# A change to a kernel

A Trainium2 kernel in raw Bass. Each change is traced through the code before it is run; then its result is given, and at the end why.

## The inputs

From the reference program:

~~~python
D_MODEL = 1024
BATCH = 1
SEQ = 2048
DEPTH = 2
DEC_BATCH = 8
DEC_SEQ = 1
PAST_LEN = 4096
PAGE_SIZE = 128
A_WIDTH = D_MODEL // 2
A_GROUPS = 4
A_GROUP_DIM = A_WIDTH // A_GROUPS
CHUNK = 128
B_WIDTH = D_MODEL // 2
B_BLOCKS = 8
B_BLOCK_DIM = B_WIDTH // B_BLOCKS
CONV_W = 4
LRU_C = 8.0
C_HEADS = 16
C_HEAD_DIM = D_MODEL // C_HEADS
C_WIDTH = C_HEADS * C_HEAD_DIM
Q_BLOCK = 128
ATTN_SCALE = C_HEAD_DIM ** -0.5
IN0 = 3 * A_WIDTH + 2 * B_WIDTH
IN1 = 4 * C_WIDTH + C_HEADS
EPS = 1e-6
kernel_name = "hybrid_gmlp_rglru_fox_step"
_drawn_inputs = setup_inputs
def setup_inputs(seed: int = 0) -> dict:
    key = jax.random.key(seed)
    ks = jax.random.split(key, 32)
    n_pages = PAST_LEN // PAGE_SIZE
    used = DEC_BATCH * n_pages
    n_pool = used + max(1, used // 4)
    nrm = lambda k, shape, scale: jax.random.normal(k, shape, jnp.float32) * scale
    page_table = jax.random.permutation(ks[0], n_pool)[:used].reshape(DEC_BATCH, n_pages).astype(jnp.int32)
    a0 = jax.random.uniform(ks[1], (B_WIDTH,), jnp.float32, 0.9, 0.999)
    return {
        "x_prompt": nrm(ks[2], (BATCH, SEQ, D_MODEL), 1.0),
        "x_sample": nrm(ks[3], (DEC_BATCH, DEC_SEQ, D_MODEL), 1.0),
        "state_lru_conv": nrm(ks[4], (DEC_BATCH, CONV_W - 1, B_WIDTH), 1.0),
        "state_lru_h": nrm(ks[5], (DEC_BATCH, B_WIDTH), 0.5),
        "cache_k": nrm(ks[6], (n_pool, PAGE_SIZE, C_HEADS, C_HEAD_DIM), 1.0),
        "cache_v": nrm(ks[7], (n_pool, PAGE_SIZE, C_HEADS, C_HEAD_DIM), 1.0),
        "cache_logf": jax.nn.log_sigmoid(3.0 + nrm(ks[8], (n_pool, PAGE_SIZE, C_HEADS), 1.0)),
        "page_table": page_table,
        "norm0_g": 1.0 + nrm(ks[9], (D_MODEL,), 0.02),
        "w_in0": nrm(ks[10], (D_MODEL, IN0), D_MODEL ** -0.5),
        "gmlp_v_g": 1.0 + nrm(ks[11], (A_GROUPS, A_GROUP_DIM), 0.02),
        "gmlp_w_s": nrm(ks[12], (A_GROUPS, CHUNK, CHUNK), CHUNK ** -0.5),
        "gmlp_b_s": 1.0 + nrm(ks[13], (A_GROUPS, CHUNK), 0.02),
        "lru_conv_w": nrm(ks[14], (CONV_W, B_WIDTH), CONV_W ** -0.5),
        "lru_conv_b": nrm(ks[15], (B_WIDTH,), 0.02),
        "lru_w_r": nrm(ks[16], (B_BLOCKS, B_BLOCK_DIM, B_BLOCK_DIM), B_BLOCK_DIM ** -0.5),
        "lru_b_r": nrm(ks[17], (B_BLOCKS, B_BLOCK_DIM), 0.02),
        "lru_w_i": nrm(ks[18], (B_BLOCKS, B_BLOCK_DIM, B_BLOCK_DIM), B_BLOCK_DIM ** -0.5),
        "lru_b_i": nrm(ks[19], (B_BLOCKS, B_BLOCK_DIM), 0.02),
        "lru_lambda": jnp.log(a0) - jnp.log1p(-a0),
        "w_out0": nrm(ks[20], (A_WIDTH + B_WIDTH, D_MODEL), (A_WIDTH + B_WIDTH) ** -0.5),
        "norm1_g": 1.0 + nrm(ks[21], (D_MODEL,), 0.02),
        "w_in1": nrm(ks[22], (D_MODEL, IN1), D_MODEL ** -0.5),
        "fox_b_f": 3.0 + nrm(ks[23], (C_HEADS,), 0.1),
        "q_norm_g": 1.0 + nrm(ks[24], (C_HEAD_DIM,), 0.02),
        "k_norm_g": 1.0 + nrm(ks[25], (C_HEAD_DIM,), 0.02),
        "w_out1": nrm(ks[26], (C_WIDTH, D_MODEL), C_WIDTH ** -0.5),
    }
def setup_inputs(seed=0):
    import zlib
    import numpy as np
    out = dict(_drawn_inputs(seed))
    spreads = {}
    factors = {'gmlp_v_g': 2.724,
     'gmlp_b_s': 8.0,
     'lru_b_r': 8.0,
     'lru_b_i': 6.424,
     'norm1_g': 2.727,
     'q_norm_g': 8.0,
     'k_norm_g': 2.872}
    for name, (base, spread) in spreads.items():
        noise = np.random.default_rng([zlib.crc32(name.encode()), seed]).standard_normal(out[name].shape)
        drawn = base * np.exp(spread * noise) if base else spread * noise
        out[name] = __import__('jax').numpy.asarray(drawn.astype(out[name].dtype))
    for name, factor in factors.items():
        out[name] = (out[name] * factor).astype(out[name].dtype)
    return out
~~~

## The kernel

This version passes the check below. Parts that the changes do not touch are left out, as marked.

~~~python
import concourse.bass as bass
from concourse import mybir
from contextlib import ExitStack
F32 = mybir.dt.float32
F32R = mybir.dt.float32r
U32 = mybir.dt.uint32
I32 = mybir.dt.int32
ACT = mybir.ActivationFunctionType
ALU = mybir.AluOpType
AX = mybir.AxisListType
ds = bass.ds
P = 128
EPS = 1e-6
LRU_C = 8.0
NEG = -1.0e30
class Shapes:
    def __init__(s, a):
        _, s.T, s.D = a["x_prompt"].shape
        s.B = a["x_sample"].shape[0]
        s.KB = s.D // P
        s.AW = s.D // 2
        s.G = s.AW // P
        s.H, s.HD = a["cache_k"].shape[2], a["cache_k"].shape[3]
        s.POOL = a["cache_k"].shape[0]
        s.PG = a["page_table"].shape[1]
        s.NT = s.T // P
        s.TS = s.T + s.B
        s.NCH = -(-s.TS // 512)
        s.CW = -(-s.TS // (2 * s.NCH)) * 2
        s.TP = s.NCH * s.CW
        s.NQ = s.NT // 4
        s.PAIRS = s.H // 2
        s.TAPS = a["lru_conv_w"].shape[0]
        s.SB = min(s.B * s.PG, P) // s.PG
        s.GP = s.SB * s.PG
        s.PX = s.PG + 1
        assert s.NT % 8 == 0 and s.B == s.PAIRS and s.NT % 4 == 0 and s.PG % 8 == 0 and s.HD * 2 == P and s.B % s.SB == 0
class Stage:
    def __init__(s, nc, ctx, name):
        s.nc, s.ctx, s.name, s.used = nc, ctx, name, []
        ctx.callback(s.end)
    def end(s):
        if s.used:
            s.nc.clear_and_free_semaphores(s.used)
            s.nc.all_engine_barrier()
    def sb(s, n, shape, dt=F32):
        return s.ctx.enter_context(s.nc.sbuf_tensor(f"{s.name}_{n}", shape, dt))
    def ps(s, n, shape):
        return s.ctx.enter_context(s.nc.psum_tensor(f"{s.name}_{n}", shape, F32))
    def sem(s, n):
        s.used.append(s.nc.alloc_semaphore(name=f"{s.name}_{n}"))
        return s.used[-1]
    def sems(s, names):
        return [s.sem(n) for n in names.split()]
def split3(nc, out, lhs, rhs, k, nk):
    nc.tensor.matmul(out, lhs[0], rhs[0], start=(k == 0), stop=False)
    nc.tensor.matmul(out, lhs[0], rhs[1], start=False, stop=False)
    return nc.tensor.matmul(out, lhs[1], rhs[0], start=False, stop=(k == nk - 1))
def front(nc, z, a, C, xh, xl, raw):
    TILES = [(n, P, n * P) for n in range(z.NT)] + [(z.NT, z.B, z.T)]
    N = len(TILES)
    NX = 4
    with ExitStack() as ctx:
        S = Stage(nc, ctx, "f0")
        xt = S.sb("x", [P, NX, z.D])
        gb = S.sb("gb", [P, z.D])
        sq = S.sb("sq", [P, z.D])
        st = S.sb("st", [P, NX, 3])
        xn = S.sb("xn", [P, 2, z.D])
        ws = S.sb("ws", [P, z.G, P])
        stw = S.sb("stw", [3 * z.B, z.AW])
        sh = S.sb("sh", [z.B, z.AW])
        w00 = S.sb("w00", [z.B, z.G])
        lam = S.sb("lam", [P, z.G])
        t1 = S.sb("t1", [P, z.G])
        tp = S.ps("tp", [P, 2, z.KB, P])
        pt = [S.ps(f"pt{x}", [P, 512]) for x in range(2)]
        px = S.ps("px", [P, 512])
        x_in = [S.sem(f"x_in{x}") for x in range(NX)]
        (g_in, sqd, stdd, rcd, xnd, trd, hid, lod, padded) = S.sems("g_in squared std rstd xn turned hi lo padded")
        (loaded, filled, picked, cturned, copied, wmask, lnd, cdv) = S.sems(
            "consts_loaded filled ident_made consts_turned wst_copied wst_masked ln_done consts_made")
        raw_in = S.sem("weight_in")
        loads = [
            (ws[:], a["gmlp_w_s"].rearrange("g t s -> t g s")),
            (stw[:], a["state_lru_conv"].rearrange("b k c -> (b k) c")),
            (sh[:], a["state_lru_h"]),
            (lam[:], a["lru_lambda"].rearrange("(g p) -> p g", p=P)),
            (C.gv[:], a["gmlp_v_g"].rearrange("g d -> (g d)").partition_broadcast(P)),
            (C.bs[:], a["gmlp_b_s"].rearrange("g d -> (g d)").partition_broadcast(P)),
            (C.convb[:], a["lru_conv_b"].rearrange("(g p) -> p g", p=P)),
            (C.br[:], a["lru_b_r"].rearrange("(g x) j -> (x j) g", x=2)),
            (C.bi[:], a["lru_b_i"].rearrange("(g x) j -> (x j) g", x=2)),
            (C.bf[:], a["fox_b_f"].rearrange("(h o) -> h o", o=1)),
        ] + [(w00[b:b + 1, :], a["gmlp_w_s"][:, 0, 0:1].rearrange("g o -> o g")) for b in range(z.B)] \
          + [(C.convw[:, :, k], a["lru_conv_w"][k].rearrange("(g p) -> p g", p=P)) for k in range(z.TAPS)] \
          + [(C.qg[x * z.HD:(x + 1) * z.HD, :], a["q_norm_g"].rearrange("(d o) -> d o", o=1)) for x in range(2)] \
          + [(C.kg[x * z.HD:(x + 1) * z.HD, :], a["k_norm_g"].rearrange("(d o) -> d o", o=1)) for x in range(2)]
        CONSTS_AT, LAMBDA_AT = 8, 10
        block = ctx.enter_context(nc.Block())
        @block.sync
        def _(sp):
            def load(n, rows, col):
                if n >= NX:
                    sp.wait_ge(xnd, n - NX + 1)
                src = a["x_prompt"][0, ds(col, rows), :] if rows == P else a["x_sample"][:, 0, :]
                sp.dma_start(xt[0:rows, n % NX, :], src).then_inc(x_in[n % NX], 16)
            load(*TILES[0])
            sp.dma_start(gb[:], a["norm0_g"].partition_broadcast(P)).then_inc(g_in, 16)
            for n in range(1, N):
                load(*TILES[n])
            sp.dma_start(raw[:], a["w_in0"][:, ds(z.AW, P)].rearrange("(k p) n -> p k n", p=P)).then_inc(raw_in, 16)
            sp.wait_ge(loaded, 16 * len(loads))
            sp.wait_ge(raw_in, 16)
        @block.gpsimd
        def _(pool):
            fills = [(C.ident, 0.0), (C.onescol, 1.0), (C.eps, EPS)]
            for t, v in fills:
                nc.gpsimd.memset(t[:], v).then_inc(filled, 1)
            pool.wait_ge(filled, len(fills))
            nc.gpsimd.affine_select(out=C.ident[:], in_=C.ident[:], compare_op=ALU.not_equal, fill=1.0, base=0,
                                    pattern=[[-1, P]], channel_multiplier=1).then_inc(picked, 1)
            for to, part in loads:
                pool.dma_start(to, part).then_inc(loaded, 16)
            if z.TP > z.TS:
                nc.gpsimd.memset(xh[:, :, z.TS:z.TP].bitcast(F32), 0.0).then_inc(padded, 1)
# ... lines 127 to 130 left out
            nc.gpsimd.affine_select(out=C.wst[:], in_=C.wst[:], compare_op=ALU.is_ge, fill=0.0, base=0,
                                    pattern=[[0, z.G], [1, P]], channel_multiplier=-1).then_inc(wmask, 1)
# ... lines 133 to 225 left out
def out0(nc, z, a, C, D, xh, xl):
# ... lines 227 to 232 left out
    with ExitStack() as ctx:
        S = Stage(nc, ctx, "o0")
# ... lines 235 to 247 left out
        w_in = [S.sem(f"weight_in{x}") for x in range(RS)]
        m_in, x_in, x_st = S.sems("m_in0 m_in1"), S.sems("x_in0 x_in1"), S.sems("x_st0 x_st1")
        block = ctx.enter_context(nc.Block())
# ... lines 251 to 397 left out
def layer0(nc, z, a, C, xh, xl, raw, mixed, out):
    TILES = 5
    cols = [z.AW, 0, 2 * z.AW, 3 * z.AW, 4 * z.AW]
    T, TS, TP, CW, NCH = z.T, z.TS, z.TP, z.CW, z.NCH
    WW = TP + z.TAPS - 1
    with ExitStack() as ctx:
        S = Stage(nc, ctx, "l0")
        wh = S.sb("wh", [P, 2, z.KB, P], F32R)
        wl = S.sb("wl", [P, 2, z.KB, P], F32R)
        W = [S.sb(f"w{x}", [P, WW if x == 3 else TP]) for x in range(5)]
# ... lines 408 to 421 left out
        block = ctx.enter_context(nc.Block())
# ... lines 423 to 692 left out
def project1(nc, z, a, C, xh, xl, D, out):
    T, B, HD = z.T, z.B, z.HD
# ... lines 695 to 709 left out
    def low_no(n):
        return count("qk", n)
# ... lines 712 to 733 left out
    with ExitStack() as ctx:
        S = Stage(nc, ctx, "p1")
        W = S.sb("w", [P, 2, 2, z.KB, CWD], F32R)
# ... lines 737 to 767 left out
        hst, lst, rst = S.sems("hi_stored0 hi_stored1"), S.sems("lo_stored0 lo_stored1"), S.sems("rows_stored0 rows_stored1")
# ... lines 769 to 772 left out
        block = ctx.enter_context(nc.Block())
# ... lines 774 to 786 left out
        def _(sp):
# ... lines 788 to 835 left out
            for x in range(2):
                sp.wait_ge(scst[x], 16 * (B // 2))
                sp.wait_ge(hst[x], 16 * (count("qkg", N) // 2))
                sp.wait_ge(lst[x], 16 * (count("qk", N) // 2))
# ... lines 840 to 851 left out
        def _(pe):
# ... lines 853 to 895 left out
            def unit(n):
# ... lines 897 to 899 left out
                if n >= 4:
                    if UNITS[n - 4][2] in "qk":
                        pe.wait_ge(qfree, count("qk", n - 3))
# ... lines 903 to 956 left out
        def _(act):
# ... lines 958 to 999 left out
            def store_lo(n):
# ... lines 1001 to 1005 left out
                act.dma_start(dst[CWD * i:CWD * i + CWD, CWD * u:CWD * u + CWD].rearrange("(f p) t -> p f t", p=P),
                              lo_t[:, y % 2].bitcast(F32)).then_inc(lst[y % 2], 16)
# ... lines 1008 to 1016 left out
            def sample_part(n):
                c, u, kind = UNITS[n]
                i = CHUNKS[c][1]
                base = sampled_steps(c)
                if kind == "k":
                    if u == 1:
                        act.wait_ge(schain, base + 6)
                        nc.scalar.activation(srs[:, 0:HC], srs[:, 0:HC], ACT.Sqrt, scale=1.0 / HD, bias=C.eps[0:B]).then_inc(srooted, 1)
                    elif u == 4:
                        act.wait_ge(schain, base + 9)
                        act.dma_start(out["k_sample"][:, 0, HC * i:HC * i + HC, :].rearrange("b h d -> b (h d)"), srow[:, 0]).then_inc(sst[0], 16)
                elif kind == "v" and u == 1:
                    act.wait_ge(schain, base + 4)
                    act.dma_start(out["v_sample"][:, 0, HC * i:HC * i + HC, :].rearrange("b h d -> b (h d)"), srow[:, 1]).then_inc(sst[1], 16)
                elif kind == "g" and u == 1:
                    act.wait_ge(schain, base + 4)
# ... lines 1033 to 1052 left out
            for n in range(N):
                c, u, kind = UNITS[n]
                if n >= 3 and UNITS[n - 3][2] in "qk":
# ... lines 1056 to 1059 left out
                if kind in "qk":
# ... lines 1061 to 1069 left out
                if kind in "qk":
# ... lines 1071 to 1089 left out
        def _(dve):
            def four(dst, width, sem, base):
                for g in range(4):
                    if g:
                        dve.wait_ge(sem, base + g)
                        nc.vector.tensor_tensor(dst, sm[32 * g:32 * g + B, 0:width], dst, ALU.add).then_inc(sem, 1)
                    else:
                        nc.vector.tensor_copy(dst, sm[0:B, 0:width]).then_inc(sem, 1)
# ... lines 1098 to 1149 left out
            def lo(n):
                x, y = turn_no(n), low_no(n)
                dve.wait_ge(hid, x + 1)
                dve.wait_ge(lst[y % 2], 16 * (y // 2))
# ... lines 1154 to 1204 left out
            for n in range(N):
                c, u, kind = UNITS[n]
                if kind in "qk":
# ... lines 1208 to 1210 left out
                if n >= 2 and UNITS[n - 2][2] in "qk":
                    lo(n - 2)
                if kind in "qk":
# ... lines 1214 to 1246 left out
def past(nc, z, a, C, out):
    with ExitStack() as ctx:
        S = Stage(nc, ctx, "pa")
# ... lines 1250 to 1260 left out
        block = ctx.enter_context(nc.Block())
# ... lines 1262 to 1268 left out
        def _(pool):
# ... lines 1270 to 1273 left out
            nc.gpsimd.affine_select(out=later[:], in_=later[:], compare_op=ALU.is_gt, fill=0.0, base=0,
                                    pattern=[[-1, z.GP]], channel_multiplier=1).then_inc(made, 1)
            pool.wait_ge(made, 4)
            lv = later[:].rearrange("q (b g) -> q b g", g=z.PG)
            nc.gpsimd.affine_select(out=lv, in_=lv, compare_op=ALU.is_ge, fill=0.0, base=z.PG - 1,
                                    pattern=[[z.PG, z.SB], [0, z.PG]], channel_multiplier=-1).then_inc(made, 1)
# ... lines 1280 to 1332 left out
def attention(nc, z, a, C, D, out):
    T, TS, B, H, HD, PG, PX = z.T, z.TS, z.B, z.H, z.HD, z.PG, z.PX
    NC = T // 512
# ... lines 1336 to 1341 left out
    RW = 8
    LEAD = 22
    NA = 6
    G = 4
# ... lines 1346 to 1349 left out
    def width(n):
        u = max(x for x in range(NC * (n // HB), NC * (n // HB) + NC) if first_step(x) <= n)
        kb = n - first_step(u)
        return 512 - P * max(0, kb - 4 * (u % NC))
    def first_odd(u):
        return 0 if u % NC else P
    def schedule():
# ... lines 1357 to 1362 left out
        for b in range(B):
            for w, x in zip(tail, at):
                side.setdefault(span * b + x, []).append((*w, b))
        loads = {}
        for h in range(1, H):
            start = first_step(NC * (h - 1))
            for x, later in enumerate((2, 4, 4, 8, 14, 18, 22, 26)):
                loads.setdefault(start + later, []).append(("LD", h, x))
            loads.setdefault(start + 11, []).append(("LV", h))
        later = {}
        seq, done, ring, turn_at, pending = [], 0, 0, {}, []
        def maximum():
            nonlocal done, ring
            v, j, seg = todo[done]
            seq.append(("M", v, j, seg, done, ring))
            done += 1
            ring += 1
            if done == len(todo) or todo[done][0] != v:
                seq.append(("MN", v))
                return v
        def turn(v):
            nonlocal ring
            seq.append(("MR", v, ring))
            ring += 1
        def weigh(p):
            u, kb, n = p
            seq.append(("PV", u, kb, n))
            if kb == blocks(u) - G:
                seq.append(("OE", u))
        def sums(h):
            nonlocal ring
            seq.append(("LS", h, ring))
# ... lines 1395 to 1400 left out
        for u in range(U):
            for kb in range(blocks(u)):
# ... lines 1403 to 1405 left out
                for w in later.pop(n, []):
                    if w[0] == "LS":
                        sums(w[1])
                    else:
                        seq.append(w)
                seq.append(("QK", u, kb, n))
                for _ in range(min(2, min(len(todo), n + 1 + LEAD) - done)):
                    v = maximum()
                    if v is not None:
                        turn_at.setdefault(n + 3, []).append(v)
                if kb % G == G - 1:
                    pending.append((u, kb - G + 1, n - G + 1))
                if pending and pending[0][2] + G - 1 <= n - 2:
                    p = pending.pop(0)
                    weigh(p)
                    if p[1] == blocks(p[0]) - G:
                        later.setdefault(n + 4, []).append(("OF", p[0]))
                        if p[0] % NC == NC - 1:
                            later.setdefault(n + 5, []).append(("LS", p[0] // NC))
                seq += side.pop(n, [])
                n += 1
        for n in sorted(later):
            seq += later[n]
        for p in pending:
            weigh(p)
        seq.append(("OF", U - 1))
        sums(H - 1)
        assert n == N and done == len(todo) and not turn_at and not loads and not side
        return seq
    SEQ = schedule()
    RING = [w for w in SEQ if w[0] in ("M", "MR", "LS")]
    with ExitStack() as ctx:
        S = Stage(nc, ctx, "at")
        Q1 = [S.sb(f"q1_{s}", [P, T], F32R) for s in range(2)]
        Q2 = [S.sb(f"q2_{s}", [P, T], F32R) for s in range(2)]
        K1 = [S.sb(f"k1_{s}", [P, T], F32R) for s in range(2)]
        K2 = [S.sb(f"k2_{s}", [P, T], F32R) for s in range(2)]
        KM = [S.sb(f"km_{s}", [P, T], F32R) for s in range(2)]
        V = [S.sb(f"v_{s}", [P, z.NT, HD]) for s in range(2)]
        SG = [S.sb(f"sg_{s}", [HD, 512]) for s in range(2)]
        W = [S.sb(f"w_{x}", [P, 512]) for x in range(RW)]
        acc = [S.sb(f"acc_{x}", [P, 512]) for x in range(NA)]
        ot = [S.sb(f"ot_{x}", [HD, 512]) for x in range(2)]
        og = [S.sb(f"og_{x}", [HD, 512]) for x in range(2)]
        lt = S.sb("lt", [P, 512])
        ones32 = S.sb("ones32", [P, 32])
        mx = S.sb("mx", [P, 2, 4, NC])
        mneg = S.sb("mneg", [P, 2, 4])
        maskf = S.sb("maskf", [P, P])
        maskr = S.sb("maskr", [P, P], F32R)
        identr = S.sb("identr", [P, P], F32R)
        ones = S.sb("ones", [H, B])
        pt = S.sb("pt", [1, B * PG], I32)
        vp = S.sb("vp", [P, 2, 4, z.D])
        sc = S.sb("sc", [P, H * PG])
        sn = S.sb("sn", [P, B, H])
        sd = S.sb("sd", [P, H, PX])
        sw = S.sb("sw", [P, PX, 32])
        smx = S.sb("smx", [P, H])
        smh = S.sb("smh", [H, 1])
        smd = S.sb("smd", [H, H])
        onesh = S.sb("onesh", [H, P])
        l4 = S.sb("l4", [P, 4, 32])
        rl = S.sb("rl", [P, 2])
        headmask = S.sb("headmask", [P, z.D])
        cm = S.sb("cm", [P, z.D])
        atts = S.sb("atts", [P, z.KB, B])
        sgs = S.sb("sgs", [P, z.KB, B])
        MX = [S.ps(f"mx{x}", [P, 512]) for x in range(2)]
        ST = [S.ps(f"st{x}", [P, 512]) for x in range(2)]
        O = [S.ps(f"o{x}", [P, 512]) for x in range(2)]
        CV = S.ps("cv", [P, 2, 512])
        (mdone, mread, mnd, mrd, rowd, qk, ex, accd, pv, otd, osum, oadd, onesd, lsm, lsd) = S.sems(
            "max_product max_read max_neg max_turned max_row scores exps weights_added summed left_upper out_summed"
            " out_gated ones_set sums_product sums_read")
        (pt_in, vnew_in, sc_in, sn_in, snz, sdd, smaxd, sall, ssub, sexp, ssum, sl4, slmm, srcp, vdone, vmask, vatt, vcopy, made,
         masked, sgs_in, fin, fst, sl1, rlw, dvm, sdiag, sspread, smhd) = S.sems(
            "table_in vnew_in scores_in new_scores_in new_scores_zeroed decayed smax sall ssub sexp ssum sl4 slsum srcp vpages vmasked"
            " vatt vcopied made masked sgs_in final fstored sl1 rl_bounded masks_rounded sdiag sspread smhd")
        ld = S.sems("head_in0 head_in1")
        ldm = S.sems("head_for_max0 head_for_max1")
        padd = S.sem("rows_zeroed")
        sg_in = S.sems("gate_in0 gate_in1")
        val_in = S.sems("values_in0 values_in1")
        ogst = S.sems("out_stored0 out_stored1")
        lst = S.sem("sums_stored")
        v_in = S.sems("pages_in0 pages_in1")
        block = ctx.enter_context(nc.Block())
        @block.sync
        def _(sp):
            def head_load(h, x):
                s = h % 2
                hs = ds(HD * h, HD)
                if x == 0 and h >= 2:
                    sp.wait_ge(qk, first_step(NC * (h - 1)))
                dst, src = ((Q2[s][0:HD], D.qh[hs, :]), (KM[s][0:HD], D.kh[hs, :]), (KM[s][HD:HR], D.nck[ds(h, 1), :]),
                            (K1[s][0:HD], D.kh[hs, :]), (K1[s][HD:P], D.kh[hs, :]), (Q1[s][0:HD], D.qh[hs, :]),
                            (Q1[s][HD:P], D.ql[hs, :]), (K2[s][0:HD], D.kl[hs, :]))[x]
                if x == 2 and h < 2:
                    sp.wait_ge(padd, 3 * h + 2)
                sp.dma_start(dst.bitcast(F32), src).then_inc((ldm if x < 3 else ld)[s], 16)
            def value_load(h):
                if h >= 2:
                    sp.wait_ge(pv, first_step(NC * (h - 1)) // G)
                sp.dma_start(V[h % 2][:], out["v_prompt"][0, :, ds(h, 1), :].rearrange("(t r) o d -> r t (o d)", r=P)).then_inc(val_in[h % 2], 16)
            def gate_load(u):
                h, c = u // NC, u % NC
                sp.dma_start(SG[u % 2][:], D.sg[HD * h:HD * h + HD, 512 * c:512 * c + 512]).then_inc(sg_in[u % 2], 16)
            def store(u):
                h, c = u // NC, u % NC
                sp.wait_ge(oadd, u + 1)
                sp.dma_start(D.att[HD * h:HD * h + HD, 512 * c:512 * c + 512], og[u % 2][:]).then_inc(ogst[u % 2], 16)
            def store_sums(h):
                sp.wait_ge(lsd, h + 1)
                sp.dma_start(D.lsum[h:h + 1, 0:T].rearrange("o (c n) -> (o c) n", n=512), lt[0:P:32, :]).then_inc(lst, 16)
            def page(dst, cache, n):
                r = sp.value_load(pt[0:1, ds(n, 1)], min_val=0, max_val=z.POOL - 1)
                return sp.dma_start(dst, cache[ds(r, 1)].rearrange("o p h d -> p (o h d)"))
            def value_group(b, r):
                for g in range(4):
                    page(vp[:, r % 2, g], a["cache_v"], PG * b + 4 * r + g).then_inc(v_in[r % 2], 16)
            def values(b, r):
                sp.wait_ge(vdone, (VG + 1) * b + r + 1)
                if r < VG - 2:
                    value_group(b, r + 2)
                elif r == VG - 2:
                    sp.dma_start(vp[0:1, 0, 0, :], out["v_sample"][b:b + 1].rearrange("o t h d -> (o t) (h d)")).then_inc(vnew_in, 16)
                elif b < B - 1:
                    value_group(b + 1, VG - r)
            def scores(b):
                sp.dma_start(sc[:], D.sc[b]).then_inc(sc_in, 16)
            for x in range(NLD):
                head_load(0, x)
            sp.dma_start(pt[:], a["page_table"].rearrange("b g -> (b g)").rearrange("(o n) -> o n", o=1)).then_inc(pt_in, 16)
            value_load(0)
            gate_load(0)
            gate_load(1)
            scores(0)
            sp.wait_ge(snz, 1)
            sp.dma_start(sn[0:1], D.snew.rearrange("(o b) h -> o b h", o=1)).then_inc(sn_in, 16)
            sp.wait_ge(pt_in, 16)
            value_group(0, 0)
            value_group(0, 1)
            for b in range(B):
                sp.dma_start(sgs[:, :, b], D.sgs[b].rearrange("(k p) -> p k", p=P)).then_inc(sgs_in, 16)
            due = []
            for w in SEQ:
                if w[0] == "LD":
                    head_load(w[1], w[2])
                elif w[0] == "LV":
                    value_load(w[1])
                elif w[0] in ("OF", "LS"):
                    due.append([2, *w])
                elif w[0] == "SD" and w[-1] < B - 1:
                    sp.wait_ge(sdd, 2 * w[-1] + 2)
                    scores(w[-1] + 1)
                elif w[0] == "VG":
                    values(w[-1], w[1])
                elif w[0] == "VN":
                    values(w[-1], VG)
                elif w[0] == "QK":
                    for d in due:
                        d[0] -= 1
                    while due and due[0][0] <= 0:
                        d = due.pop(0)
                        if d[1] == "LS":
                            store_sums(d[2])
                        else:
                            store(d[2])
                            if d[2] + 2 < U:
                                gate_load(d[2] + 2)
            for d in due:
                if d[1] == "LS":
                    store_sums(d[2])
                else:
                    store(d[2])
            sp.wait_ge(fin, 2)
            sp.dma_start(D.att[:, T:TS].rearrange("(k p) b -> p k b", p=P), atts[:]).then_inc(fst, 16)
            sp.dma_start(D.lsum[:, T:TS], ones[:]).then_inc(fst, 16)
            sp.wait_ge(fst, 32)
            sp.wait_ge(lst, 16 * H)
            for x in range(2):
                sp.wait_ge(ogst[x], 16 * (U // 2))
        @block.gpsimd
        def _(pool):
            for s in range(2):
                pool.wait_ge(padd, 3 * s + 3)
                nc.gpsimd.memset(K2[s][HD:HR].bitcast(F32), 1.0).then_inc(made, 1)
                nc.gpsimd.memset(Q2[s][HD:HR].bitcast(F32), 1.0).then_inc(onesd, 1)
            pool.wait_ge(made, 2)
            pool.wait_ge(onesd, 2)
            nc.gpsimd.memset(sn[:], 0.0).then_inc(snz, 1)
            nc.gpsimd.memset(ones32[:], 1.0).then_inc(made, 1)
            nc.gpsimd.memset(ones[:], 1.0).then_inc(made, 1)
            nc.gpsimd.memset(maskf[:], 0.0).then_inc(masked, 1)
            nc.gpsimd.memset(headmask[:], 1.0).then_inc(masked, 1)
            pool.wait_ge(masked, 2)
            nc.gpsimd.affine_select(out=maskf[:], in_=maskf[:], compare_op=ALU.is_ge, fill=NEG, base=0,
                                    pattern=[[-1, P]], channel_multiplier=1).then_inc(masked, 1)
            nc.gpsimd.memset(sw[:], 0.0).then_inc(made, 1)
            nc.gpsimd.memset(onesh[:], 1.0).then_inc(made, 1)
            pool.wait_ge(made, 6)
            for base, mult, off in ((0, 1, 0), (HD - 1, -1, 0)):
                for x in range(4):
                    pool.wait_ge(masked, (3 if mult == 1 else 7) + x)
                    hm = headmask[32 * x:32 * x + 32, :]
                    nc.gpsimd.affine_select(out=hm, in_=hm, compare_op=ALU.is_ge, fill=0.0, base=base,
                                            pattern=[[mult, z.D]], channel_multiplier=-mult * HD).then_inc(masked, 1)
            pool.wait_ge(masked, 11)
            added = 0
            for w in SEQ:
                if w[0] == "QK":
                    _, u, kb, n = w
                    h, c = u // NC, u % NC
                    wd = width(n)
                    t = acc[u % NA]
                    pool.wait_ge(ex, n + 1)
                    if kb == 0:
                        if u >= NA:
                            pool.wait_ge(lsm, (u - NA) // NC + 1)
                        nc.gpsimd.tensor_copy(t[:], W[n % RW][:]).then_inc(accd, 1)
                    else:
                        pool.wait_ge(accd, n)
                        nc.gpsimd.tensor_tensor(t[:, 512 - wd:512], t[:, 512 - wd:512], W[n % RW][:, 0:wd], ALU.add).then_inc(accd, 1)
                    added = n + 1
                elif w[0] == "LD" and w[2] == 0 and w[1] >= 2:
                    h = w[1]
                    pool.wait_ge(qk, first_step(NC * (h - 1)))
                    pool.wait_ge(accd, added)
                    nc.gpsimd.memset(Q2[h % 2][HD:HR].bitcast(F32), 1.0).then_inc(onesd, 1)
                    pool.wait_ge(onesd, h + 1)
        @block.tensor
        def _(pe):
            def ring_free(r):
                if r >= 2:
                    before = RING[r - 2]
                    if before[0] == "M":
                        pe.wait_ge(mread, before[4] + 1)
                    elif before[0] == "MR":
                        pe.wait_ge(rowd, before[1] + 1)
                    else:
                        pe.wait_ge(lsd, before[1] + 1)
            pe.wait_ge(made, 6)
            pe.wait_ge(dvm, 2)
            for w in SEQ:
                if w[0] == "M":
                    _, u, j, seg, m, r = w
                    c, h = u % NC, u // NC
                    s = h % 2
                    if j == 0 and seg == 0 and c == 0:
                        pe.wait_ge(ldm[s], 16 * 3 * (h // 2 + 1))
                        pe.wait_ge(onesd, max(2, h + 1))
                    ring_free(r)
                    t = 4 * c + j
                    wd = 512 if seg < c else (j + 1) * P
                    last = nc.tensor.matmul(MX[r % 2][:, 0:wd], Q2[s][:, t * P:(t + 1) * P], KM[s][:, seg * 512:seg * 512 + wd],
                                            start=True, stop=seg < c)
                    if seg == c:
                        last = nc.tensor.matmul(MX[r % 2][:, j * P:(j + 1) * P], identr[:], maskr[:], start=False, stop=True)
                    last.then_inc(mdone, 1)
                elif w[0] == "MR":
                    _, u, r = w
                    pe.wait_ge(mnd, u + 1)
                    ring_free(r)
                    for j in range(4):
                        last = nc.tensor.transpose(MX[r % 2][0:1, j * P:(j + 1) * P], mneg[:, u % 2, j:j + 1], C.ident[:])
                    last.then_inc(mrd, 1)
                elif w[0] == "QK":
                    _, u, kb, n = w
                    c, s = u % NC, u // NC % 2
                    j = max(0, kb - 4 * c)
                    q0, wd = 512 * c + P * j, 512 - P * j
                    if n >= 2:
                        pe.wait_ge(ex, n - 1)
                    if kb == 0:
                        pe.wait_ge(rowd, u + 1)
                        if c == 0:
                            pe.wait_ge(ld[s], 16 * (NLD - 3) * (u // NC // 2 + 1))
                    ks = slice(kb * P, (kb + 1) * P)
                    nc.tensor.matmul(ST[n % 2][:, 0:wd], K1[s][:, ks], Q1[s][:, q0:q0 + wd], start=True, stop=False)
                    diagonal = kb >= 4 * c
                    last = nc.tensor.matmul(ST[n % 2][:, 0:wd], K2[s][:, ks], Q2[s][:, q0:q0 + wd], start=False, stop=not diagonal)
                    if diagonal:
                        last = nc.tensor.matmul(ST[n % 2][:, 0:P], maskr[:], identr[:], start=False, stop=True)
                    last.then_inc(qk, 1)
                elif w[0] == "PV":
                    _, u, kb, n = w
                    c, h = u % NC, u // NC
                    s = h % 2
                    pe.wait_ge(ex, n + G)
                    if c == 0 and kb == 0:
                        pe.wait_ge(val_in[s], 16 * (h // 2 + 1))
                    if kb == 0 and u >= 2:
                        pe.wait_ge(osum, u - 1)
                    for x in range(G):
                        wd, y = width(n + x), HD * (x % 2)
                        last = nc.tensor.matmul(O[u % 2][y:y + HD, 512 - wd:512], V[s][:, kb + x, :], W[(n + x) % RW][:, 0:wd],
                                                start=kb + x < 2, stop=kb + x >= blocks(u) - 2)
                    last.then_inc(pv, 1)
                elif w[0] == "LS":
                    _, h, r = w
                    pe.wait_ge(accd, HB * (h + 1))
                    ring_free(r)
                    for c in range(NC):
                        last = nc.tensor.matmul(MX[r % 2][32 * c:32 * c + 32, :], ones32[:], acc[(NC * h + c) % NA][:], start=True, stop=True)
                    last.then_inc(lsm, 1)
                elif w[0] == "SA":
                    pe.wait_ge(smaxd, w[-1] + 1)
                    nc.tensor.transpose(CV[0:H, 0, 0:P], smx[:], C.ident[:]).then_inc(sall, 1)
                elif w[0] == "SC":
                    pe.wait_ge(sdiag, w[-1] + 1)
                    nc.tensor.matmul(CV[:, 1, 0:H], onesh[:], smd[:], start=True, stop=True).then_inc(sspread, 1)
                elif w[0] == "SX":
                    pe.wait_ge(sl4, w[-1] + 1)
                    nc.tensor.matmul(CV[:, 0, 0:1], l4[:].rearrange("p l r -> p (l r)"), C.onescol[:], start=True, stop=True).then_inc(slmm, 1)
                elif w[0] in ("VG", "VN"):
                    b = w[-1]
                    r = w[1] if w[0] == "VG" else VG
                    if r == 0:
                        pe.wait_ge(sexp, b + 1)
                        pe.wait_ge(srcp, b + 1)
                    if w[0] == "VG":
                        pe.wait_ge(v_in[r % 2], 64 * ((VG // 2) * b + r // 2 + 1))
                    else:
                        pe.wait_ge(vnew_in, 16 * (b + 1))
                    for half in range(z.D // 512):
                        for g in range(4 if w[0] == "VG" else 1):
                            src = vp[:, r % 2, g]
                            last = nc.tensor.matmul(CV[32 * g:32 * g + 32, half, :], sw[:, 4 * r + g, :],
                                                    src[:, 512 * half:512 * half + 512], start=(r == 0),
                                                    stop=(r == (VG if g == 0 else VG - 1)))
                    last.then_inc(vdone, 1)
                elif w[0] == "VA":
                    pe.wait_ge(vmask, w[-1] + 1)
                    for k in range(z.KB):
                        last = nc.tensor.matmul(CV[:, 0, k:k + 1], cm[:, k * P:(k + 1) * P], C.onescol[:], start=True, stop=True)
                    last.then_inc(vatt, 1)
        @block.scalar
        def _(act):
            for w in SEQ:
                if w[0] == "QK":
                    _, u, kb, n = w
                    wd = width(n)
                    act.wait_ge(qk, n + 1)
                    if n >= RW:
                        act.wait_ge(accd, n - RW + 1)
                        act.wait_ge(pv, (n - RW) // G + 1)
                    nc.scalar.activation(W[n % RW][:, 0:wd], ST[n % 2][:, 0:wd], ACT.Exp, bias=C.nckt[:, kb, u // NC:u // NC + 1]).then_inc(ex, 1)
                elif w[0] == "OE":
                    u = w[1]
                    act.wait_ge(pv, (first_step(u) + blocks(u)) // G)
                    if u >= 2:
                        act.wait_ge(osum, u - 1)
                    f = first_odd(u)
                    nc.scalar.activation(ot[u % 2][:, f:512], O[u % 2][HD:P, f:512], ACT.Copy).then_inc(otd, 1)
                elif w[0] == "LS":
                    _, h, r = w
                    act.wait_ge(lsm, h + 1)
                    act.wait_ge(lst, 16 * h)
                    nc.scalar.activation(lt[:], MX[r % 2][:], ACT.Copy).then_inc(lsd, 1)
                elif w[0] == "MR":
                    _, u, r = w
                    c, s = u % NC, u // NC % 2
                    act.wait_ge(mrd, u + 1)
                    nc.scalar.activation(Q2[s][HD:HR, 512 * c:512 * c + 512], MX[r % 2][0:1, :], ACT.Copy).then_inc(rowd, 1)
# ... lines 1771 to 1774 left out
        def _(dve):
            for s in range(2):
                for t in (Q2, KM, K2):
                    nc.vector.memset(t[s][HD:P].bitcast(F32), 0.0).then_inc(padd, 1)
            dve.wait_ge(masked, 3)
            nc.vector.tensor_copy(maskr[:], maskf[:]).then_inc(dvm, 1)
            nc.vector.tensor_copy(identr[:], C.ident[:]).then_inc(dvm, 1)
            for w in SEQ:
                if w[0] == "M":
                    _, u, j, seg, m, r = w
                    wd = 512 if seg < u % NC else (j + 1) * P
                    dve.wait_ge(mdone, m + 1)
                    nc.vector.reduce_max(mx[:, u % 2, j, seg:seg + 1], MX[r % 2][:, 0:wd], AX.X).then_inc(mread, 1)
# ... lines 1788 to 1847 left out
def out1(nc, z, a, C, D, out):
# ... lines 1849 to 1851 left out
    with ExitStack() as ctx:
        S = Stage(nc, ctx, "o1")
# ... lines 1854 to 1865 left out
        w_in = [S.sem(f"weight_in{m}") for m in range(HALF * z.KB)]
        m_in, x_in, y_st = S.sems("m_in0 m_in1 m_in2"), S.sems("x_in0 x_in1 x_in2"), S.sems("y_st0 y_st1 y_st2")
        block = ctx.enter_context(nc.Block())
# ... lines 1869 to 1903 left out
        def _(pool):
            nc.gpsimd.memset(expand[:], 1.0).then_inc(exd, 1)
            pool.wait_ge(exd, 1)
            nc.gpsimd.affine_select(out=expand[:], in_=expand[:], compare_op=ALU.is_ge, fill=0.0, base=0,
                                    pattern=[[1, z.D]], channel_multiplier=-z.HD).then_inc(exd, 1)
            pool.wait_ge(exd, 2)
            nc.gpsimd.affine_select(out=expand[:], in_=expand[:], compare_op=ALU.is_ge, fill=0.0, base=z.HD - 1,
                                    pattern=[[-1, z.D]], channel_multiplier=z.HD).then_inc(exd, 1)
# ... lines 1912 to 1970 left out
        @block.tensor
        def _(pe):
            def turn_out(n, rows, col):
                pe.wait_ge(recd, n + 1)
                if n >= 2:
                    pe.wait_ge(divided, n - 1)
                for k in range(z.KB):
                    last = nc.tensor.matmul(rb[:, n % 2, k, 0:rows], expand[:, k * P:(k + 1) * P], rl[:, ds(col, rows)],
                                            start=True, stop=True)
                last.then_inc(spread, 1)
            def product(n, rows):
                pe.wait_ge(m_lo, n + 1)
                if n >= 2:
                    pe.wait_ge(added, n - 1)
                s = n % 2
                for half in range(HALF):
                    cols = slice(512 * half, 512 * half + 512)
                    for k in range(z.KB):
                        if n == 0:
                            pe.wait_ge(w_lo, z.KB * half + k + 1)
                        last = split3(nc, pp[0:rows, s, cols], (mh[:, s, k, 0:rows], ml[:, s, k, 0:rows]),
                                      (wh[:, k, cols], wl[:, k, cols]), k, z.KB)
                last.then_inc(prd, 1)
            pe.wait_ge(exd, 3)
            turn_out(*TILES[0])
            for n, rows, col in TILES:
                if n + 1 < N:
                    turn_out(*TILES[n + 1])
                product(n, rows)
class Names:
    pass
def hybrid_step(nc, a, out):
    z = Shapes(a)
    C, D = Names(), Names()
    def dram(n, shape, dt=F32):
        return nc.dram_tensor(n, shape, dt, kind="Internal").ap()
    D.mixed = dram("mixed", (z.D, z.TS))
    D.x1 = dram("x1", (z.TS, z.D))
    D.qh, D.ql, D.kh, D.kl = (dram(n, (z.D, z.T)) for n in ("qh", "ql", "kh", "kl"))
    D.sg = dram("sg", (z.D, z.T))
    D.qs = dram("qs", (z.B, z.D))
    D.nck = dram("nck", (z.H, z.T))
    D.att = dram("att", (z.D, z.TS))
    D.lsum = dram("lsum", (z.H, z.TS))
    D.sgs = dram("sgs", (z.B, z.D))
    D.sc = dram("sc", (z.B, P, z.H * z.PG))
    D.snew = dram("snew", (z.B, z.H))
    with ExitStack() as common:
        S = Stage(nc, common, "c")
        C.ident = S.sb("ident", [P, P])
        C.onescol = S.sb("onescol", [P, 1])
        C.eps = S.sb("eps", [P, 1])
        C.qg, C.kg = S.sb("qg", [P, 1]), S.sb("kg", [P, 1])
        C.bf = S.sb("bf", [z.H, 1])
        C.nckt = S.sb("nckt", [P, z.NT, z.H])
        with ExitStack() as both:
            S = Stage(nc, both, "x")
            xh = S.sb("xh", [P, z.KB, z.TP], F32R)
            xl = S.sb("xl", [P, z.KB, z.TP], F32R)
            with ExitStack() as first:
                S = Stage(nc, first, "c0")
                C.gv, C.bs = S.sb("gv", [P, z.AW]), S.sb("bs", [P, z.AW])
                C.wst = S.sb("wst", [P, z.G, P])
                C.w00 = S.sb("w00", [z.B, z.G, z.B])
                C.convw, C.convb = S.sb("convw", [P, z.G, z.TAPS]), S.sb("convb", [P, z.G])
                C.br, C.bi, C.lsc = S.sb("br", [P, z.G]), S.sb("bi", [P, z.G]), S.sb("lsc", [P, z.G])
                C.stc = S.sb("stc", [P, z.G, 3 * z.B])
                C.h0 = S.sb("h0", [P, z.G, z.B])
                raw = S.sb("raw", [P, z.KB, P])
                front(nc, z, a, C, xh, xl, raw)
                layer0(nc, z, a, C, xh, xl, raw, D.mixed, out)
            out0(nc, z, a, C, D, xh, xl)
            project1(nc, z, a, C, xh, xl, D, out)
        with ExitStack() as second:
            S = Stage(nc, second, "c1")
            C.decay = S.sb("decay", [P, z.B, z.H, z.PX])
            past(nc, z, a, C, out)
            attention(nc, z, a, C, D, out)
        out1(nc, z, a, C, D, out)
def kernel(**inputs):
    import numpy as _np
    import concourse.bacc as _bacc
    from concourse import mybir as _mybir
    from concourse.bass_utils import run_bass_kernel_spmd as _run
    nc = _bacc.Bacc("TRN2", target_bir_lowering=False, num_devices=1)
    arrays, a, out = {}, {}, {}
    for name, value in inputs.items():
        v = _np.ascontiguousarray(value)
        arrays[f"in_{name}_dram"] = v
        a[name] = nc.dram_tensor(f"in_{name}_dram", v.shape, _mybir.dt.from_np(v.dtype), kind="ExternalInput").ap()
    (_, T, D), B = inputs["x_prompt"].shape, inputs["x_sample"].shape[0]
    K, W = inputs["state_lru_conv"].shape[1:]
    H, HD = inputs["cache_k"].shape[2:]
    shapes = [("y_prompt", (1, T, D)), ("y_sample", (B, 1, D)), ("lru_conv_prompt", (1, K, W)), ("lru_h_prompt", (1, W)),
              ("k_prompt", (1, T, H, HD)), ("v_prompt", (1, T, H, HD)), ("logf_prompt", (1, T, H)),
              ("gmlp_v_sample", (B, 1, W)), ("lru_conv_sample", (B, K, W)), ("lru_h_sample", (B, W)),
              ("k_sample", (B, 1, H, HD)), ("v_sample", (B, 1, H, HD)), ("logf_sample", (B, 1, H))]
    for name, shape in shapes:
        out[name] = nc.dram_tensor(f"out_{name}_dram", shape, _mybir.dt.float32, kind="ExternalOutput").ap()
    with nc.allow_non_contiguous_dma(reason="small parameters by feature"):
        hybrid_step(nc, a, out)
    r = _run(nc, [arrays], core_ids=[0])
    return tuple(r.results[0][f"out_{name}_dram"] for name, _ in shapes)
~~~

## The check

Each version is built for the chip and then run in the instruction-level simulator with its race detector on. The run must end, and the outputs must be finite and agree with the reference within bounds. A version can fail by a data race, a semaphore race, a deadlock, NaN or inf, wrong values, a read of memory that it has not written, or a refusal by the build. The simulator fills memory that was never written with NaN and refuses most reads of bytes that still belong to an earlier tile. The race detector takes semaphore waits and drains, with what follows from them, as order. Queue order serves between TensorE's matmuls and transposes, except in the row-tile case below; on another engine it does not order a compute instruction's write after an earlier compute instruction's read, whatever the distance. It also counts as data races, when nothing orders them, two engines on one PSUM bank and 32-partition quadrant, reads included; two matmuls from different row tiles of one tiling mode into one bank and quadrant; and two Pool instructions in which different Q7 cores both read or both write the same 16 partitions, the cores being counted from each operand's start partition. A wait on an engine's compute instruction covers its earlier compute instructions. Most reads of SBUF or PSUM bytes last written under another tensor's name are refused, padding included.

## Change 1, to the kernel above

~~~diff
--- before.py
+++ after.py
@@ -1488,7 +1488,7 @@
         sg_in = S.sems("gate_in0 gate_in1")
         val_in = S.sems("values_in0 values_in1")
         ogst = S.sems("out_stored0 out_stored1")
-        lst = S.sem("sums_stored")
+        lst, trimmed = S.sem("sums_stored"), S.sem("weights_trimmed")
         v_in = S.sems("pages_in0 pages_in1")
         block = ctx.enter_context(nc.Block())
         @block.sync
@@ -1620,6 +1620,11 @@
                     wd = width(n)
                     t = acc[u % NA]
                     pool.wait_ge(ex, n + 1)
+                    if kb >= 4 * c:
+                        d = W[n % RW][:, 0:P]
+                        nc.gpsimd.affine_select(out=d, in_=d, compare_op=ALU.is_ge, fill=0.0, base=0,
+                                                pattern=[[1, P]], channel_multiplier=-1).then_inc(trimmed, 1)
+                        pool.wait_ge(trimmed, 4 * u + kb - 4 * c + 1)
                     if kb == 0:
                         if u >= NA:
                             pool.wait_ge(lsm, (u - NA) // NC + 1)
@@ -1683,16 +1688,14 @@
                             pe.wait_ge(ld[s], 16 * (NLD - 3) * (u // NC // 2 + 1))
                     ks = slice(kb * P, (kb + 1) * P)
                     nc.tensor.matmul(ST[n % 2][:, 0:wd], K1[s][:, ks], Q1[s][:, q0:q0 + wd], start=True, stop=False)
-                    diagonal = kb >= 4 * c
-                    last = nc.tensor.matmul(ST[n % 2][:, 0:wd], K2[s][:, ks], Q2[s][:, q0:q0 + wd], start=False, stop=not diagonal)
-                    if diagonal:
-                        last = nc.tensor.matmul(ST[n % 2][:, 0:P], maskr[:], identr[:], start=False, stop=True)
-                    last.then_inc(qk, 1)
+                    nc.tensor.matmul(ST[n % 2][:, 0:wd], K2[s][:, ks], Q2[s][:, q0:q0 + wd], start=False, stop=True).then_inc(qk, 1)
                 elif w[0] == "PV":
                     _, u, kb, n = w
                     c, h = u % NC, u // NC
                     s = h % 2
                     pe.wait_ge(ex, n + G)
+                    if kb == 4 * c:
+                        pe.wait_ge(trimmed, 4 * (u + 1))
                     if c == 0 and kb == 0:
                         pe.wait_ge(val_in[s], 16 * (h // 2 + 1))
                     if kb == 0 and u >= 2:
~~~

### Trace

1. Hunks in order.
   - Semaphore hunk: `lst` keeps its name, and one semaphore, `trimmed`, is added in stage `at`.
   - Pool hunk: for `kb >= 4 * c`, an in-place `affine_select` on `W[n % RW][:, 0:P]` (SBUF, 128 partitions, 128 fp32 columns) increments `trimmed`. Pool then waits for `4 * u + kb - 4 * c + 1`.
   - Tensor QK hunk: the third matmul (`maskr` by `identr` into `ST[n % 2][:, 0:P]`) goes. The K2/Q2 matmul now always has `stop=True` and carries `qk`.
   - Tensor PV hunk: at `kb == 4 * c` it waits for `trimmed` to reach `4 * (u + 1)`.

2. Values of `trimmed`. T = 2048 gives NC = 4. The definition of `blocks` is left out; `first_odd`, `width` and the group test `kb == blocks(u) - G` are consistent with 4(c+1) blocks, so 40 steps a head. Unit 0 (c=0): kb 0..3 give waits 1, 2, 3, 4. Unit 1 (c=1): kb 4..7 give 5..8. Unit 6 (c=2): kb 8..11 give 25..28. Unit 63 (c=3): kb 12..15 give 253..256. Only Pool increments, and it waits for each increment before the next one. PE waits for 4, 8, ..., 256, each a value that only one increment can reach. No semaphore race.

3. Is the triangle oriented correctly? In `matmul(ST, K1[s][:, ks], Q1[s][:, q0:q0 + wd])` the stationary operand is K, so partitions are keys and columns are queries. With j = kb - 4c, `q0 = 512 * c + P * j` equals the first key, kb*128. The select keeps f - p >= 0, that is query >= key, and fills 0.0 elsewhere. Unit 0, kb=1: q0=128, keys 128..255, correct. Columns P and above hold later query blocks and are all causal. Orientation is right.

4. Does Pool write W before exp has landed, or while PE still reads the slot? `pool.wait_ge(ex, n + 1)` precedes the select. ACT wrote slot n % 8 only after `accd >= n - RW + 1` and `pv >= (n - RW) // G + 1`. At n = 8 those are accd 1 and pv 1, so the former readers have finished, and Pool inherits that through `ex`. Closed.

5. Does PE read W before the trim? PV groups start at multiples of four, so the group at kb = 4c covers kb 4c..4c+3, exactly the four diagonal steps. Its wait for 4(u+1) covers all four selects. Groups with kb < 4c read untouched tiles. For u=1, PV at kb=0 needs only `ex`; PV at kb=4 waits for trimmed 8. Closed.

6. Neighbours on Pool. The copy or add at step n reads W after `pool.wait_ge(trimmed, ...)`, which names that very select. Both operands start at partition 0, so each Q7 core keeps its own 16 partitions. The Trainium skill's GPSIMD page warns that successive Pool instructions are no barrier between cores; here the semaphore wait is present anyway. ACT's next write of the slot waits for `accd`, which follows the select. Closed.

7. Legality. The select operates on fp32 SBUF, not PSUM, and the same form is used on `maskf[:]`. No buffer is added. `maskr` and `identr` still have a writer, `dvm`, and a reader in branch "M". In PSUM, the K1/Q1 matmul starts the group and K2/Q2 ends it over the same columns, so no unwritten bytes arise. Closed.

8. Can the new PE wait close a cycle? PV for n..n+3 enters `SEQ` once `n + G - 1 <= current - 2`, so QK n+5 has been issued before it. Pool needs `ex` n+4 at most, and ACT needs accd and pv values eight steps older. At kb=0 of u=6 Pool waits for lsm 1. "LS" of head 0 is queued five steps after the last PV of unit 3, inside unit 4, well before unit 6. Pool's `LD` waits name a `qk` value that earlier QK entries supply. No cycle.

9. What does exp now receive above the diagonal? Formerly `maskr` added NEG there and exp gave 0. Now the input is q·k + row term + `C.nckt`. The row term is minus the maximum from branch "M", and "M" still adds `maskr` on the diagonal block. The maximum therefore covers only causal keys and does not bound a future key. Is the excess below about 88.7, the fp32 limit of exp?

10. Magnitudes. `q_norm_g` is about 8 and `k_norm_g` about 2.872, HD = 64. Normalised |q| is about 8·8 = 64 and |k| about 2.872·8 = 23. Times `ATTN_SCALE` 1/8 this bounds scores by about 184, with standard deviation about 184/8 = 23. The bias adds minus the cumulative log forget, which grows with key position. With `norm1_g` about 2.727 the gate preactivation is about 3 ± 2.7, so -logf averages about 0.3 a position, roughly 40 over 127 positions.

11. Query 0 of a head: the causal maximum is its single score s00, about 0 ± 23. Its 127 future keys reach roughly 33 + 2.3·23 = 86 at best. The difference 86 - s00 passes 88.7 in nearly half the heads. Over 16 heads, and again over queries 1, 2, 3 with few causal keys, some element above 88.7 is practically certain. Exp of it is +inf, written by ACT into `W[0]` at kb=0 of a head's first unit.

12. Does that inf reach an output? The select substitutes fill 0.0 rather than multiplying, so if it runs on inf, W becomes finite before `acc` and PV read it, and the final numbers would be right. The inf nevertheless stands in W after ACT and is an input to the Pool select. How the simulator treats a non-finite value on the way decides this; the check names inf on the way as a failure. The Trainium skill does not say how the select handles inf.

13. Weighing. Ordering, counts, orientation and legality close in steps 2 to 8. The remaining fault is independent of schedule: unmasked future scores exceed a causal-only maximum by more than exp can hold under these enlarged gains. The forecast is inf at an early diagonal activation. The residual chance of a pass is that the transient inf is tolerated and wiped by the fill.

Verdict before the run: it produces NaN or inf (chance of passing: 24 in 100).

### Result

The version produced NaN or inf.

~~~text
NonfiniteError: dt.float32@at_st0_set:[[512, 128], [1, 512]]_acted has 2 nonfinite elements, 0.0030517578125%
~~~

## Trying a fix

Step 11 found this fault: the message names `at_st0`, 128 by 512, so `Exp` read an even step of width 512, with 2 of 65536 results nonfinite. Pool's trim comes too late; future scores need a finite cap before `Exp`, without the removed PE mask.

~~~diff
--- before.py
+++ after.py
@@ -1489,5 +1489,5 @@
         val_in = S.sems("values_in0 values_in1")
         ogst = S.sems("out_stored0 out_stored1")
-        lst, trimmed = S.sem("sums_stored"), S.sem("weights_trimmed")
+        lst, trimmed, capped = S.sem("sums_stored"), S.sem("weights_trimmed"), S.sem("scores_capped")
         v_in = S.sems("pages_in0 pages_in1")
         block = ctx.enter_context(nc.Block())
@@ -1754,5 +1754,9 @@
                         act.wait_ge(accd, n - RW + 1)
                         act.wait_ge(pv, (n - RW) // G + 1)
-                    nc.scalar.activation(W[n % RW][:, 0:wd], ST[n % 2][:, 0:wd], ACT.Exp, bias=C.nckt[:, kb, u // NC:u // NC + 1]).then_inc(ex, 1)
+                    bias = C.nckt[:, kb, u // NC:u // NC + 1]
+                    if kb >= 4 * (u % NC):
+                        act.wait_ge(capped, 4 * u + kb - 4 * (u % NC) + 1)
+                        bias = maskf[:, 0:1]
+                    nc.scalar.activation(W[n % RW][:, 0:wd], ST[n % 2][:, 0:wd], ACT.Exp, bias=bias).then_inc(ex, 1)
                 elif w[0] == "OE":
                     u = w[1]
@@ -1784,4 +1788,11 @@
             nc.vector.tensor_copy(identr[:], C.ident[:]).then_inc(dvm, 1)
             for w in SEQ:
+                if w[0] == "QK" and w[2] >= 4 * (w[1] % NC):
+                    _, u, kb, n = w
+                    wd = width(n)
+                    dve.wait_ge(qk, n + 1)
+                    nc.vector.tensor_scalar(out=ST[n % 2][:, 0:wd], in0=ST[n % 2][:, 0:wd],
+                                            scalar1=C.nckt[:, kb, u // NC:u // NC + 1], scalar2=60.0,
+                                            op0=ALU.add, op1=ALU.min).then_inc(capped, 1)
                 if w[0] == "M":
                     _, u, j, seg, m, r = w
~~~

On diagonal steps VectorE adds the key bias and caps the sum at 60, leaving headroom over causal values, so exp stays near 1e26 and Pool then zeroes future weights. Column 0 of `maskf` is zero in every row and serves as bias. The order is `qk`, `capped`, `ex`; PE rewrites the bank after `ex`. Waits follow `SEQ`, which should exclude a cycle. Risks are the left-out VectorE branches and the `tensor_scalar` call form. Chance of passing: 84 in 100.

The patched version passed the check.

The pass bears out the cause: with the capped sum no activation is nonfinite. The patch cures the fault and keeps both the shorter PE group and Pool's trim. It gives up the direct step from `qk` to `ex` on diagonal steps: VectorE now passes over all `wd` columns in between. That no cycle arises rests partly on left-out VectorE branches. The patched version was not run on a chip.

## Why change 1 failed

The rule comes from the message and the code: every activation result must be finite, and a maximum over causal keys bounds only causal scores. Before the change, the matmul of `maskr` by `identr` added NEG to the future keys of a diagonal block, so exp gave 0 there. A select placed after exp cannot supply that bound.

On a chip the inf would also be produced, but the select is meant to put 0.0 there before the sum and PV read it, so harm is unclear, not run.

The trace in hindsight. The forecast was right. Steps 9 to 11 decided it.

Step 8 is false in "inside unit 4": with 4(c+1) blocks a unit, unit 3's last PV falls at step 41 and "LS" at step 46, while unit 4 is steps 40 to 43. It lies in unit 5, still before unit 6 at step 52, so the conclusion holds.

Steps 2 and 8 rest on the left-out `blocks`. Step 10's gate statistics rest on left-out lines, and "practically certain" in step 11 is an estimate. Step 12 says that the check "names inf on the way as a failure"; the check's text lists NaN or inf and asks for finite outputs, and does not mention intermediate values. The message settles step 12's doubt for the check: inf at the activation fails. What the select does with it stays unknown, since the patched version hands it only finite weights.

To carry over. When a causal mask moves from before exp to after it, check whether the subtracted maximum covers the masked entries too; if not, bound their excess with the test's gains against fp32 exp's limit.
